# Two-layer block with SSM, two attentions, convolution and gated feed-forward

A Trainium2 kernel in raw Bass, and a series of changes to it. Each change is traced through the code, then its result is given.

The kernel runs a list of weight stages, each split into steps that `steps` emits singly or as a loop of two steps a turn. The scalar and vector engines split each weight slot into high and low parts in `WH` and `WL`, the tensor engine multiplies them into alternating PSUM bank pairs, and the scalar and vector engines evacuate the sums. Between these stages stand the SSM scan, the two attentions, the convolutions and the norms, which use fixed SBUF offsets that are reused over time. Counting semaphores such as `slot_done`, `bank_free`, `w_lo` and `ff_lo` order the engines, and a `Chain` orders instructions of one engine through its own semaphore.

## The inputs

The reference program's inputs, by name, type and shape:

~~~text
x: float32 [1, 512, 1024]
c: float32 [1, 1024]
w_ada: float32 [1024, 3072]
b_ada: float32 [3072]
norm_w: float32 [1024]
w_in: float32 [1024, 8472]
conv_w: float32 [4, 1280]
conv_b: float32 [1280]
dt_bias: float32 [16]
a_log: float32 [16]
d_skip: float32 [16]
ssm_norm_w: float32 [1024]
b_f: float32 [8]
b_gate: float32 [2048]
w_proj_ssm: float32 [1024, 1024]
w_proj_att: float32 [1024, 1024]
w_out: float32 [1024, 1024]
final_norm_w: float32 [1024]
p_2: float32 [2, 1, 512, 256]
a_pw1_w_2: float32 [1, 1024, 2048]
a_pw1_b_2: float32 [1, 2048]
a_dw_w_2: float32 [1, 31, 1024]
a_dw_b_2: float32 [1, 1024]
a_ln_g_2: float32 [1, 1024]
a_ln_b_2: float32 [1, 1024]
a_pw2_w_2: float32 [1, 1024, 1024]
a_pw2_b_2: float32 [1, 1024]
b_wq_2: float32 [1, 1024, 1024]
kv_wk_2: float32 [1024, 1024]
kv_wv_2: float32 [1024, 1024]
b_wo_2: float32 [1, 1024, 1024]
ln_mix_g_2: float32 [2, 1024]
ln_mix_b_2: float32 [2, 1024]
ffn_w_up_2: float32 [2, 1024, 2816]
ffn_w_gate_2: float32 [2, 1024, 2816]
ffn_conv_w_2: float32 [2, 3, 2816]
ffn_conv_b_2: float32 [2, 2816]
ffn_w_down_2: float32 [2, 2816, 1024]
ple_w_gate_2: float32 [2, 1024, 1024]
ple_w_proj_2: float32 [2, 256, 1024]
ln_ffn_g_2: float32 [2, 1024]
ln_ffn_b_2: float32 [2, 1024]
~~~

## The kernel

This version passes the check below. Parts that the changes do not touch are left out, as marked.

~~~python
from contextlib import ExitStack
import numpy as np
import concourse.bass as bass
from concourse import mybir
F32 = mybir.dt.float32
F32R = mybir.dt.float32r
BF16 = mybir.dt.bfloat16
ACT = mybir.ActivationFunctionType
ALU = mybir.AluOpType
AX_X = mybir.AxisListType.X
P = 128
D = 1024
T = 512
KC = D // P
NT = T // P
SSM_HEADS, SSM_P, SSM_N, SSM_GROUPS = 16, 64, 64, 2
SSM_INNER = SSM_HEADS * SSM_P
HPG = SSM_HEADS // SSM_GROUPS
CONV_K = 4
XBC = SSM_INNER + 2 * SSM_GROUPS * SSM_N
XBC_C = XBC // P
FOX_HEADS = 8
SB_HEADS, SB_DIM = 16, 64
DW_K = 31
PAD = DW_K - 1
FFN = 2816
FC = FFN // P
FCONV_K = 3
PLE = 256
PC = PLE // P
LN_EPS, RMS_EPS = 1e-5, 1e-6
ALPHA = float((2.0 * 2) ** 0.25)
NEG = -1e30
HALF_ULP = 2.0 ** -24
Z0 = 0
XBC0 = Z0 + SSM_INNER
DT0 = XBC0 + XBC
Q0 = DT0 + SSM_HEADS
K0 = Q0 + D
V0 = K0 + D
# ... lines 41 to 43 left out
SMALL = 32 + FOX_HEADS
DOWN_S = 3
STAGES = [("xbc", XBC_C // 2), ("z", 4), ("ssm_out", 8), ("q", 4), ("k", 4), ("v", 4), ("za", 4), ("att_out", 8),
# ... lines 47 to 54 left out
NSLOTS = _g
COUNT = dict(STAGES)
# ... lines 57 to 64 left out
NPAR = _c
class Step:
    def __init__(self, first, turn=0):
        self.first, self.turn = first, turn
    def val(self, mul=1, add=0):
        return mul * self.first + add + 2 * mul * self.turn
    def half(self, mul=1, add=0):
        return (mul * self.first + add) // 2 + mul * self.turn
    def odd(self, mul=1, add=0):
        return (mul * self.first + add) % 2
class Chain:
    def __init__(self, eng, sem):
        self.eng, self.sem, self.base, self.k = eng, sem, 0, 0
    def did(self, ins):
        ins.then_inc(self.sem, 1)
        self.k += 1
    def settle(self):
        self.eng.wait_ge(self.sem, self.base + self.k)
def steps(eng, chain, n, per, body, head=0, tail=0):
    tail += (n - head - tail) % 2
    begin = chain.base + chain.k if chain else 0
    def one(s):
        if chain:
            chain.base, chain.k = begin + s.val(per), 0
        body(s)
        assert not chain or chain.k == per, (chain.k, per)
    for i in range(head):
        one(Step(i))
    turns = (n - head - tail) // 2
    if turns > 0:
        with eng.Fori(0, turns) as t:
            for i in range(2):
                one(Step(head + i, t))
    for i in range(n - tail, n):
        one(Step(i))
    if chain:
        chain.base, chain.k = begin + per * n, 0
def build(nc, w, w_ada, w_small, w_ple, p_t, x_t, par, out):
    with ExitStack() as ctx:
        KB = 1024
        base = (nc.sbuf_base + 31) // 32 * 32
        def at(name, kb, shape, dt=F32):
            return nc.alloc_sbuf_tensor_at(name, shape, dt, offset=base + int(kb * KB))
        def sem(name):
            return ctx.enter_context(nc.semaphore(name))
        X = at("X", 0, [P, KC, T])
        H = at("H", 16, [P, KC, T], F32R)
        L = at("L", 32, [P, KC, T], F32R)
        RAW = at("RAW", 48, [P, 2, 16, P])
        WH = at("WH", 64, [P, 2, 16, P], F32R)
        WL = at("WL", 80, [P, 2, 16, P], F32R)
        A = 96
        TT = at("TT", 188, [P, 4, T])
        CS = at("CS", 196, [P, T])
        MISC = 198
        ADA = [at(f"ADA{k}", A + 12 * k if k < 7 else 32, [P, 3 * D]) for k in range(KC)]
        ADAS = at("ADAS", 16, [P, 3 * D])
        XN = at("XN", A + 36, [P, KC, T])
        XC = at("XC", A + 0, [P, XBC_C, T])
        CE = at("CE", A + 20, [P, HPG, T])
        XD = at("XD", A + 36, [P, NT, SSM_INNER])
        XDD = at("XDD", A + 52, [P, NT, SSM_INNER])
        ST = at("ST", A + 68, [P, 3, T])
        BTOK = at("BTOK", A + 74, [P, NT, P])
        CBM = at("CBM", A + 76, [P, 2, T])
        MT = at("MT", A + 80, [P, 2, T])
        SM = at("SM", A + 84, [P, 4, T])
        ZS = at("ZS", A + 36, [P, KC, T])
        YH = at("YH", A + 68, [P, KC, T], F32R)
        YL = at("YL", A + 20, [P, KC, T], F32R)
        P1 = at("P1", A + 36, [P, KC, T])
        QK = at("QK", A + 52, [P, 2 * KC, T])
        VT = at("VT", A + 20, [P, KC, T])
        VTOK = at("VTOK", A + 0, [P, NT, D])
        PT = at("PT", A + 84, [P, NT, T])
        ZA = at("ZA", A + 0, [P, KC, T])
        MH = at("MH", A + 0, [P, KC, T], F32R)
        ML = at("ML", A + 52, [P, KC, T], F32R)
        SBC = sum(T - P * k for k in range(NT))
        EX = [at(f"EX{i}", A + 36 + 5 * i, [P, SBC]) for i in range(2)]
        AT = [at("AT0", A + 46, [P, SBC]), at("AT1", A + 84, [P, SBC])]
        HC = at("HC", A + 0, [P, KC, PAD + T])
        CV = at("CV", A + 20, [P, KC, T])
        FH = at("FH", A + 0, [P, FC, T], F32R)
        FL = at("FL", A + 44, [P, FC, T], F32R)
        PPL = at("PPL", A + 16 + 1.5, [P, PC, T], F32R) if False else at("PPL", A + 88, [P, PC, T], F32R)
        PWR = at("PWR", A + 36, [P, PC, D])
        WPH = at("WPH", A + 44, [P, PC, D], F32R)
        WPL = at("WPL", A + 52, [P, PC, D], F32R)
        PR = at("PR", A + 60, [P, PC, T])
        PPH = at("PPH", A + 64, [P, PC, T], F32R)
        PAR = at("PAR", MISC, [P, NPAR])
        o = MISC + NPAR * 4 / KB
        o = int(o * 32 + 1) / 32
        def small(name, shape, dt=F32):
            nonlocal o
            t = at(name, o, shape, dt)
            n = int(np.prod(shape[1:])) * (2 if dt == BF16 else 4)
            o += (n + 31) // 32 * 32 / KB
            return t
        IDENT = small("IDENT", [P, P])
        TRI = small("TRI", [P, P])
        IDB = small("IDB", [P, P], BF16)
        M_FOX = small("M_FOX", [P, P], BF16)
        M_SB = small("M_SB", [P, P], BF16)
        M_SSM = small("M_SSM", [P, P], BF16)
        ADAV = small("ADAV", [P, 3 * KC])
        GX = small("GX", [P, KC])
        CSIL = small("CSIL", [P, KC])
        COLS = small("COLS", [P, 6])
        MEANC, ONEC, NEGC, EPS_LN, EPS_RMS, SGN = (COLS[:, i:i + 1] for i in range(6))
        STAT = small("STAT", [P, 3, NT * FOX_HEADS])
        TOK = small("TOK", [P, 3, NT, SSM_HEADS])
        EL = small("EL", [P, HPG, NT])
        AEXP = small("AEXP", [P, 1])
        assert base + o * KB <= nc.sbuf_usable_end, (o, (nc.sbuf_usable_end - base) / KB)
        SWR = at("SWR", A + 84, [P, KC, SMALL])
        SWH = at("SWH", A + 86, [P, KC, SMALL], F32R)
        SWL = at("SWL", A + 88, [P, KC, SMALL], F32R)
        PS = ctx.enter_context(nc.psum_tensor("PS", [P, 8, T], F32))
        NB, MB = PS[:, 4, :], PS[:, 5, :]
        def col(name, i=0, n=1):
            return PAR[:, PCOL[name] + i:PCOL[name] + i + n]
        def dcol(name, i):
            if isinstance(i, int):
                return col(name, i)
            return PAR[:, bass.ds(i + PCOL[name], 1)]
        def rows(t, i, n):
            return t[:, i:i + n, :] if isinstance(i, int) else t[:, bass.ds(i, n), :]
# ... lines 194 to 230 left out
        LN_OF = {N_CONV: 0, N_MIX0: 1, N_OUT0: 2, N_MIX1: 3, N_OUT1: 4}
# ... lines 232 to 235 left out
        SB_OFF = {0: 0, 1: T, 3: T + 3 * P, 2: 2 * T}
        block = ctx.enter_context(nc.Block())
        @block.gpsimd
        def _(pool):
# ... lines 240 to 243 left out
            own.did(nc.gpsimd.memset(M_SB[:], 0.0))
            own.did(nc.gpsimd.memset(M_SSM[:], 0.0))
            own.did(nc.gpsimd.memset(TRI[:], -1.0))
            for c, v in ((MEANC, 1.0 / D), (ONEC, 1.0), (NEGC, -1.0), (EPS_LN, LN_EPS), (EPS_RMS, RMS_EPS)):
                own.did(nc.gpsimd.memset(c, v))
            own.did(nc.gpsimd.memset(SGN[0:32], 1.0))
            own.settle()
            own.did(nc.gpsimd.memset(SGN[32:64], -1.0))
            own.settle()
            def select(t, op, fill, cm, step):
                nc.gpsimd.affine_select(out=t[:], in_=t[:], compare_op=op, fill=fill, base=0,
                                        pattern=[[step, P]], channel_multiplier=cm).then_inc(const_ready, 1)
            select(IDENT, ALU.not_equal, 1.0, 1, -1)
# ... lines 257 to 281 left out
        def _(pe):
            own = None
            def product(ps, wh, wl, xh, xl, start, stop):
                nc.tensor.matmul(ps, wh, xh, start=start, stop=False)
                nc.tensor.matmul(ps, wh, xl, start=False, stop=False)
                return nc.tensor.matmul(ps, wl, xh, start=False, stop=stop)
            def slot(s, stage, units, ready=None, last=True, mul=1, part=0, ks=KC, group=None):
                g0 = SLOT0[stage] + part
                p = s.odd(mul, g0)
                b = s.odd(1, GROUP0[stage])
                pe.wait_ge(w_lo, s.val(mul, g0 + 1))
                if part == 0 and not (isinstance(s.val(), int) and s.val(1, GROUP0[stage]) < 2):
                    pe.wait_ge(bank_free, s.val(1, GROUP0[stage] - 1))
                for k in range(ks):
                    if ready:
                        pe.wait_ge(ready[0], ready[1] + ready[2] * (k + 1))
                    for u, (xh, xl) in enumerate(units):
                        i = u * KC + k
                        mm = product(PS[:, 2 * b + u, :], WH[:, p, i, :], WL[:, p, i, :], xh[:, part * KC + k, :],
                                     xl[:, part * KC + k, :], part == 0 and k == 0, last and k == ks - 1)
                mm.then_inc(slot_done, 1)
            def gemm(stage, units, ready=None, pairs=False, head=0):
                def one(s):
                    first = isinstance(s.val(), int) and s.val() == 0
                    slot(s, stage, units, ready if first else None)
                steps(pe, None, COUNT[stage], 0, one, head=1 if ready else head)
            hl, ylh = (H, L), (YH, YL)
            def norm(n):
                for m in range(KC):
                    pe.wait_ge(sq_ready, KC * n + m + 1)
                    nc.tensor.matmul(NB, MEANC.to_broadcast([P, P]), TT[:, m % 2, :], start=m == 0,
                                     stop=m == KC - 1).then_inc(sq_used, 1)
            def mean(n):
                pe.wait_ge(sum_ready, LN_OF[n] + 1)
                nc.tensor.matmul(MB, MEANC.to_broadcast([P, P]), TT[:, 2, :], start=True,
                                 stop=True).then_inc(mean_ready, 1)
            pe.wait_ge(const_ready, 6)
            norm(N_X)
# ... lines 320 to 328 left out
            def xt(i):
                c, half = divmod(i, 2)
                if i >= 2:
                    pe.wait_ge(xt_used, i - 1)
                for j in range(4):
                    mm = nc.tensor.transpose(PS[:, 6 + i % 2, j * P:(j + 1) * P],
                                             XC[:, 4 * half + j, c * P:(c + 1) * P], IDENT[:])
                mm.then_inc(xt_ps, 1)
            pe.wait_ge(xc_ready, COUNT["xbc"])
            xt(0)
            xt(1)
# ... lines 340 to 380 left out
            def seg(h):
                if h < 2:
                    pe.wait_ge(e_exp, HPG - 1 + h)
                else:
                    pe.wait_ge(seg_ready, h - 1)
                ps = PS[:, 6 + h % 2, :]
                nc.tensor.matmul(ps, IDENT[0:SSM_HEADS, h:h + 1].to_broadcast([SSM_HEADS, P]), CS[0:SSM_HEADS, :],
                                 start=True, stop=False)
                nc.tensor.matmul(ps, IDB[:], M_SSM[:].unsqueeze(1).to_broadcast([P, NT, P]), start=False,
                                 stop=True).then_inc(seg_ps, 1)
            def y(h):
                i, u = divmod(h, 2)
                g, r = divmod(h, HPG)
                pe.wait_ge(mt_ready, h + 1)
                if u == 0 and i >= 2:
                    pe.wait_ge(y_used, i - 1)
                if h == 0:
                    pe.wait_ge(st_ready, NT - 1)
                    pe.wait_ge(ce_ready, HPG)
                for c in range(NT):
                    cc = slice(c * P, (c + 1) * P)
                    ps = PS[u * 64:u * 64 + 64, 4 + i % 2, cc]
                    mm = nc.tensor.matmul(ps, XD[:, c, h * 64:h * 64 + 64], MT[:, h % 2, cc], start=c == 0,
                                          stop=True, skip_group_check=True)
                    if c:
                        mm = nc.tensor.matmul(ps, ST[g * 64:g * 64 + 64, c - 1, r * 64:r * 64 + 64],
                                              CE[g * 64:g * 64 + 64, r, cc], start=False, stop=True,
                                              skip_group_check=True)
                mm.then_inc(y_ps, 1)
            seg(0)
# ... lines 411 to 419 left out
            def v_tokens(n0, done):
                pe.wait_ge(bank_free, done)
                for m in range(KC):
                    if m >= 2:
                        pe.wait_ge(vtok_ready, n0 + m - 1)
                    for c in range(NT):
                        mm = nc.tensor.transpose(PS[:, 4 + m % 2, c * P:(c + 1) * P], VT[:, m, c * P:(c + 1) * P],
                                                 IDENT[:])
                    mm.then_inc(vt_ps, 1)
            v_tokens(0, GROUP0["v"] + COUNT["v"])
            def logits(i):
                h, qb = divmod(i, NT)
                n = (qb + 1) * P
                if i < 2:
                    pe.wait_ge(vtok_ready, KC)
                else:
                    pe.wait_ge(p_exp, i - 1)
                ps = PS[:, 4 + i % 2, :]
                nc.tensor.matmul(ps[:, qb * P:n], IDB[:], M_FOX[:], start=True, stop=False, skip_group_check=True)
                nc.tensor.matmul(ps[:, 0:n], QK[:, h, qb * P:n], QK[:, KC + h, 0:n], start=False, stop=False,
                                 skip_group_check=True)
                nc.tensor.matmul(ps[:, 0:n], IDENT[32:32 + FOX_HEADS, 32 + h:33 + h].to_broadcast([FOX_HEADS, P]),
                                 CS[32:32 + FOX_HEADS, 0:n], start=False, stop=True,
                                 skip_group_check=True).then_inc(lg_ready, 1)
            def turn(i):
                h, qb = divmod(i, NT)
                pe.wait_ge(pn_ready, i + 1)
                if i:
                    pe.wait_ge(pt_ready, i)
                for kc in range(qb + 1):
                    mm = nc.tensor.transpose(PS[:, 6, kc * P:(kc + 1) * P], TT[:, i % 2, kc * P:(kc + 1) * P], IDENT[:])
                mm.then_inc(tr_ready, 1)
            def values(h):
                pe.wait_ge(pt_ready, NT * (h + 1))
                if h:
                    pe.wait_ge(ot_ready, h)
                for kc in range(NT):
                    mm = nc.tensor.matmul(PS[:, 7, kc * P:T], VTOK[:, kc, h * P:(h + 1) * P], PT[:, kc, kc * P:T],
                                          start=kc == 0, stop=True, skip_group_check=True)
                mm.then_inc(pv_done, 1)
            n = NT * FOX_HEADS
            for i in range(n + 2):
                if i < n:
                    logits(i)
                if 1 <= i <= n:
                    turn(i - 1)
                if i >= 2 and (i - 2) % NT == NT - 1:
                    values((i - 2) // NT)
            gemm("za", (hl, hl))
            gemm("att_out", (ylh, hl), (ya_lo, COUNT["za"] - 1, 0) if False else None) if False else None
            pe.wait_ge(ya_lo, COUNT["za"])
            gemm("att_out", (ylh, hl))
            pe.wait_ge(mg_lo, COUNT["att_out"])
            gemm("w_out", ((MH, ML), (MH, ML)))
            norm(N_FINAL)
            gemm("pw1", (hl, hl), (h_ready, KC * N_FINAL, 1))
# ... lines 476 to 478 left out
            def feed_forward(layer, n_mix, n_out):
# ... lines 480 to 493 left out
                gemm(f"up{layer}", (hl, hl))
                pe.wait_ge(ff_lo, FC * (layer + 1))
                down = f"down{layer}"
                def one(s):
                    for part in range(DOWN_S):
                        slot(s, down, ((FH, FL), (FH, FL)), last=part == DOWN_S - 1, mul=DOWN_S, part=part,
                             ks=min(KC, FC - part * KC))
# ... lines 501 to 507 left out
            def zs(h):
# ... lines 509 to 513 left out
                    pe.wait_ge(a_ready, h - 1)
                flat = PS[:, 4 * (h % 2):4 * (h % 2) + 3, :].rearrange("p b t -> p (b t)")
                for kc in (0, 1, 3, 2):
                    w = T - kc * P
                    reg = flat[:, SB_OFF[kc]:SB_OFF[kc] + w]
                    nc.tensor.matmul(reg, QK[r, KC + c, kc * P:(kc + 1) * P], QK[r, c, kc * P:T], start=kc != 3,
                                     stop=True, skip_group_check=True)
                    mm = nc.tensor.matmul(reg[:, 0:P], IDB[:], M_SB[:], start=False, stop=True, skip_group_check=True)
                mm.then_inc(sz_ps, 1)
            def tri(h):
                pe.wait_ge(sp_ready, h + 1)
                flat = PS[:, 4 * (h % 2):4 * (h % 2) + 3, :].rearrange("p b t -> p (b t)")
                ex = EX[h % 2]
                for kc in range(NT):
                    w = T - kc * P
                    mm = nc.tensor.matmul(flat[:, SB_OFF[kc]:SB_OFF[kc] + w], TRI[:], ex[:, SB_OFF[kc]:SB_OFF[kc] + w],
                                          start=False, stop=True, skip_group_check=True)
                    for jc in range(kc + 1, NT):
                        wj = T - jc * P
                        o = SB_OFF[kc] + (jc - kc) * P
                        mm = nc.tensor.matmul(flat[:, o:o + wj], NEGC.to_broadcast([P, P]),
                                              ex[:, SB_OFF[jc]:SB_OFF[jc] + wj], start=False, stop=True,
                                              skip_group_check=True)
                mm.then_inc(tri_done, 1)
            def sb_values(h):
                pb = (h % 2) * 64
                pe.wait_ge(a_ready, h + 1)
                if h >= 2:
                    pe.wait_ge(so_ready, h - 1)
                for kc in range(NT):
                    mm = nc.tensor.matmul(PS[pb:pb + 64, 4 * (h % 2) + 3, kc * P:T], VTOK[:, kc, h * 64:h * 64 + 64],
                                          AT[h % 2][:, SB_OFF[kc]:SB_OFF[kc] + T - kc * P], start=kc == 0,
                                          stop=True, skip_group_check=True)
                mm.then_inc(sb_pv, 1)
            for i in range(SB_HEADS + 2):
                if i < SB_HEADS:
                    zs(i)
                if 1 <= i <= SB_HEADS:
                    tri(i - 1)
# ... lines 553 to 557 left out
        def _(act):
            own = Chain(act, act_own)
            a = nc.scalar.activation
            def split_hi(s, mul, g):
                if isinstance(s.val(), int) and s.val(mul, g) >= NSLOTS:
                    return
                p = s.odd(mul, g)
                act.wait_ge(raw_in[p], 16 * s.half(mul, g) + 16)
                if not (isinstance(s.val(), int) and s.val(mul, g) < 2):
                    act.wait_ge(slot_done, s.val(mul, g - 1))
                a(WH[:, p], RAW[:, p], ACT.Copy).then_inc(w_hi, 1)
            def slots(stage, body, per=0, tail=0, head=0):
                g0 = SLOT0[stage]
                def one(s):
                    split_hi(s, 1, g0 + 1)
                    body(s, s.odd(1, GROUP0[stage]))
                steps(act, own, COUNT[stage], per, one, tail=tail, head=head)
            def evacuated(s, stage):
                act.wait_ge(slot_done, s.val(1, SLOT0[stage] + 1))
            def squares(n, src, ready=None):
                for m in range(KC):
                    if ready:
                        act.wait_ge(ready[0], ready[1] + m + 1)
                    if KC * n + m >= 2:
                        act.wait_ge(sq_used, KC * n + m - 1)
                    a(TT[:, m % 2, :], src[:, m, :], ACT.Square).then_inc(sq_ready, 1)
                act.wait_ge(sq_used, KC * (n + 1))
                a(TT[:, 2, :], NB, ACT.Sqrt, bias=EPS_LN if n in LN_OF else EPS_RMS).then_inc(std_ready, 1)
            def norm_hi(n, dst, hi, bias=None, func=ACT.Identity):
                for m in range(KC):
                    act.wait_ge(t_ready, KC * n + m + 1)
                    if bias is None:
                        a(hi[:, m, :], dst[:, m, :], ACT.Copy).then_inc(hi_ready, 1)
                    else:
                        a(hi[:, m, :], dst[:, m, :], func, bias=bias(m))
                        a(dst[:, m, :], dst[:, m, :], func, bias=bias(m)).then_inc(hi_ready, 1)
# ... lines 594 to 604 left out
            act.wait_ge(ada_ready, 1)
            norm_hi(N_X, XN, H, lambda m: ADAV[:, m:m + 1])
            def xbc(s, p):
                act.wait_ge(bank_free, s.val(1, GROUP0["xbc"] + 1))
                xc = rows(XC, s.val(2), 2)
                a(xc, xc, ACT.Silu).then_inc(xc_ready, 1)
            slots("xbc", xbc)
            act.wait_ge(dt_u, 2)
            a(SM[0:SMALL, 1, :], SM[0:SMALL, 1, :], ACT.Exp).then_inc(dt_e, 1)
            act.wait_ge(dt_w, 1)
            a(SM[0:SMALL, 3, :], SM[0:SMALL, 2, :], ACT.Ln).then_inc(dt_l, 1)
            act.wait_ge(bt_ps, 1)
            a(BTOK[:].rearrange("p c n -> p (c n)"), PS[:, 4, :], ACT.Copy).then_inc(bt_ready, 1)
# ... lines 618 to 629 left out
            def z(s, p):
                evacuated(s, "z")
                act.wait_ge(bank_free, s.val(1, GROUP0["z"]))
                a(rows(ZS, s.val(2), 2), PS[:, 2 * p:2 * p + 2, :], ACT.Silu).then_inc(bank_free, 1)
            act.wait_ge(y_ps, SSM_HEADS)
            slots("z", z)
            squares(N_SSM, XC, (yz_ready, 0))
            norm_hi(N_SSM, XC, YH)
            def gates(stage, bias0, name):
                def body(s, p):
                    evacuated(s, stage)
                    a(TT[:, p, :], PS[:, 2 * p + 1, :], ACT.Sigmoid,
                      bias=dcol(name, s.val(1, bias0))).then_inc(sig_ready, 1)
                return body
            slots("ssm_out", gates("ssm_out", 0, "b_gate"))
            def copies(stage, dst, m0, scale):
                def body(s, p):
                    evacuated(s, stage)
                    act.wait_ge(bank_free, s.val(1, GROUP0[stage]))
                    a(rows(dst, s.val(2, m0), 2), PS[:, 2 * p:2 * p + 2, :], ACT.Copy,
                      scale=scale).then_inc(bank_free, 1)
                slots(stage, body)
            copies("q", QK, 0, float(P ** -0.5))
            copies("k", QK, KC, 1.0)
            copies("v", VT, 0, 1.0)
            def p_turned(i):
                h, qb = divmod(i, NT)
                act.wait_ge(tr_ready, i + 1)
                if qb == 0 and h:
                    act.wait_ge(pv_done, h)
                a(PT[:, 0:qb + 1, qb * P:(qb + 1) * P],
                  PS[:, 6, 0:(qb + 1) * P].rearrange("p (k q) -> p k q", q=P), ACT.Copy).then_inc(pt_ready, 1)
            n = NT * FOX_HEADS
            for i in range(n + 1):
# ... lines 664 to 670 left out
                if i:
                    p_turned(i - 1)
            def za(s, p):
                evacuated(s, "za")
                act.wait_ge(bank_free, s.val(1, GROUP0["za"]))
                a(rows(ZA, s.val(2), 2), PS[:, 2 * p:2 * p + 2, :], ACT.Silu).then_inc(bank_free, 1)
                act.wait_ge(ya_ready, s.val(1, 1))
                a(rows(YH, s.val(2), 2), rows(QK, s.val(2), 2), ACT.Copy).then_inc(ya_hi, 1)
            slots("za", za)
            def att_out(s, p):
                gates("att_out", KC, "b_gate")(s, p)
                act.wait_ge(mg_ready, s.val(1, 1))
                a(rows(MH, s.val(), 1), rows(P1, s.val(), 1), ACT.Copy).then_inc(mg_hi, 1)
            slots("att_out", att_out)
            slots("w_out", lambda s, p: None)
            squares(N_FINAL, X, (bank_free_x, 0)) if False else None
            act.wait_ge(bank_free, GROUP0["w_out"] + COUNT["w_out"])
            squares(N_FINAL, X)
            norm_hi(N_FINAL, X, H)
            def load_ple(layer):
                act.dma_start(PWR[:], w_ple[layer]).then_inc(ple_in, 16)
                act.dma_start(PR[:], p_t[layer]).then_inc(ple_in, 16)
            def split_ple_hi(layer):
                act.wait_ge(ple_in, 32 * (layer + 1))
                a(WPH[:], PWR[:], ACT.Copy)
                a(PPH[:], PR[:], ACT.Copy).then_inc(ple_hi, 1)
# ... lines 697 to 702 left out
            def feed_forward(layer, n_mix, n_out):
                squares(n_mix, X, (cen_ready, KC * LN_OF[n_mix]))
                norm_hi(n_mix, X, H, lambda m: col("mix_b", KC * layer + m))
                gate = f"gate{layer}"
                def gate_body(s, p):
                    evacuated(s, gate)
                    act.wait_ge(bank_free, s.val(1, GROUP0[gate]))
                    a(TT[:, 0:2, :], PS[:, 2 * p:2 * p + 2, :], ACT.Sigmoid).then_inc(sig_ready, 1)
                slots(gate, gate_body)
                up = f"up{layer}"
                def up_body(s, p):
                    act.wait_ge(gc_ready, s.val(1, FC * layer + 1))
                    a(TT[:, p, :], TT[:, 3, :], ACT.Silu).then_inc(sl_ready, 1)
                    act.wait_ge(bank_free, s.val(1, GROUP0[up] + 1))
                    a(rows(FH, s.val(), 1), TT[:, 3:4, :], ACT.Copy).then_inc(ff_hi, 1)
                slots(up, up_body)
                down = f"down{layer}"
                def down_one(s):
                    for part in range(DOWN_S):
                        split_hi(s, DOWN_S, SLOT0[down] + part + 1)
# ... lines 723 to 729 left out
            for i in range(SB_HEADS + 1):
                if i < SB_HEADS:
# ... lines 732 to 739 left out
                    own.settle()
                    a(ex[:], ex[:], ACT.Ln, bias=1.0).then_inc(sz_exp, 1)
                if i:
                    h = i - 1
# ... lines 744 to 749 left out
            for m in range(KC):
                a(YH[:, m, :], QK[:, m, :], ACT.Copy).then_inc(so_hi, 1)
            act.wait_ge(so_lo, KC)
            load_ple(1)
# ... lines 754 to 760 left out
        def _(dve):
# ... lines 762 to 764 left out
            def split_lo(s, mul, g):
                if isinstance(s.val(), int) and s.val(mul, g) >= NSLOTS:
                    return
                p = s.odd(mul, g)
                dve.wait_ge(w_hi, s.val(mul, g + 1))
                v.tensor_tensor(WL[:, p], RAW[:, p], WH[:, p].bitcast(F32), ALU.subtract).then_inc(w_lo, 1)
            def slots(stage, body, per=0, tail=0, head=0):
                g0 = SLOT0[stage]
                def one(s):
                    split_lo(s, 1, g0 + 1)
                    body(s, s.odd(1, GROUP0[stage]))
                steps(dve, own, COUNT[stage], per, one, tail=tail, head=head)
            def evacuated(s, stage, mul=1, more=0):
                dve.wait_ge(slot_done, s.val(mul, SLOT0[stage] + 1 + more))
            def free(s, stage, ins):
                ins.then_inc(bank_free, 1)
            def earlier_free(s, stage):
                dve.wait_ge(bank_free, s.val(1, GROUP0[stage]))
            def norm_out(n, src, dst, g, hi=None, lo=None):
                dve.wait_ge(std_ready, n + 1)
                own.did(v.reciprocal(acc, acc))
                own.settle()
                def low(m):
                    dve.wait_ge(hi_ready, KC * n + m + 1)
                    v.tensor_tensor(lo[:, m, :], dst[:, m, :], hi[:, m, :].bitcast(F32),
                                    ALU.subtract).then_inc(h_ready, 1)
# ... lines 791 to 797 left out
            def center(n, src):
                dve.wait_ge(mean_ready, LN_OF[n] + 1)
                for m in range(KC):
                    v.tensor_tensor(src[:, m, :], src[:, m, :], MB, ALU.subtract).then_inc(cen_ready, 1)
# ... lines 802 to 823 left out
            norm_out(N_X, X, XN, lambda m: GX[:, m:m + 1], H, L)
            def xbc(s, p):
                evacuated(s, "xbc")
                for tap in range(CONV_K):
# ... lines 828 to 845 left out
            R = slice(0, SMALL)
# ... lines 847 to 850 left out
                            ALU.mult).then_inc(dt_u, 1)
            dve.wait_ge(dt_u, 1)
            v.scalar_tensor_tensor(E, U, -1.0, U, ALU.mult, ALU.min).then_inc(dt_u, 1)
            dve.wait_ge(dt_e, 1)
            v.tensor_scalar(W1, E, 1.0, None, ALU.add).then_inc(dt_w, 1)
            dve.wait_ge(dt_w, 1)
            own.did(v.tensor_scalar(T0, W1, -1.0, HALF_ULP, ALU.add, ALU.max))
            own.did(v.tensor_scalar(T1, W1, 1.0, None, ALU.is_equal))
            own.settle()
            own.did(v.reciprocal(T0, T0))
            own.did(v.tensor_tensor(T1, T1, E, ALU.mult))
            own.settle()
            own.did(v.tensor_tensor(T0, T0, E, ALU.mult))
# ... lines 864 to 871 left out
            S = slice(0, SSM_HEADS)
# ... lines 873 to 883 left out
            v.tensor_tensor(SM[S, 1, :].rearrange("h (c t) -> h c t", c=NT),
                            cs[:, :, P - 1:P].to_broadcast([SSM_HEADS, NT, P]), cs, ALU.subtract).then_inc(dt_x, 1)
            dve.wait_ge(dt_d, 1)
            v.tensor_tensor(SM[S, 1, :], SM[S, 1, :], SM[S, 3, :], ALU.mult).then_inc(dt_rows, 1)
# ... lines 888 to 897 left out
                def scaled(dst, which):
                    return v.tensor_tensor(dst[:, c, fs].rearrange("p (h d) -> p h d", d=SSM_P), ps,
                                           TOK[:, which, c, hs].unsqueeze(2).to_broadcast([P, 8, SSM_P]), ALU.mult)
# ... lines 901 to 919 left out
            def seg(h):
                dve.wait_ge(seg_ps, h + 1)
                if h >= 2:
                    dve.wait_ge(y_ps, h - 1)
                v.tensor_tensor(MT[:, h % 2, :].rearrange("p (c t) -> p c t", c=NT),
                                PS[:, 6 + h % 2, :].rearrange("p (c t) -> p c t", c=NT),
                                TOK[:, 0, :, h:h + 1].to_broadcast([P, NT, P]), ALU.subtract).then_inc(seg_ready, 1)
            dve.wait_ge(cb_ready, 2)
            seg(0)
# ... lines 929 to 943 left out
            slots("z", lambda s, p: None)
            dve.wait_ge(bank_free, GROUP0["z"] + COUNT["z"])
            for m in range(KC):
                v.tensor_tensor(XC[:, m, :], XC[:, m, :], ZS[:, m, :], ALU.mult).then_inc(yz_ready, 1)
            dve.wait_ge(yz_ready, KC)
            norm_out(N_SSM, XC, XC, lambda m: col("ssm_norm_w", m), YH, YL)
            def ssm_out(s, p):
                earlier_free(s, "ssm_out")
                dve.wait_ge(sig_ready, s.val(1, SIG0["ssm_out"] + 1))
                free(s, "ssm_out", v.tensor_tensor(rows(P1, s.val(), 1), PS[:, 2 * p:2 * p + 1, :], TT[:, p:p + 1, :],
                                                   ALU.mult))
# ... lines 955 to 957 left out
            def v_tokens(n0):
                for m in range(KC):
                    dve.wait_ge(vt_ps, n0 + m + 1)
                    v.tensor_copy(VTOK[:, :, m * P:(m + 1) * P],
                                  PS[:, 4 + m % 2, :].rearrange("p (c f) -> p c f", c=NT)).then_inc(vtok_ready, 1)
# ... lines 963 to 986 left out
            def za(s, p):
                dve.wait_ge(bank_free, s.val(1, GROUP0["za"] + 1))
                q = rows(QK, s.val(2), 2)
                v.tensor_tensor(q, q, rows(ZA, s.val(2), 2), ALU.mult).then_inc(ya_ready, 1)
                dve.wait_ge(ya_hi, s.val(1, 1))
                v.tensor_tensor(rows(YL, s.val(2), 2), q, rows(YH, s.val(2), 2).bitcast(F32),
                                ALU.subtract).then_inc(ya_lo, 1)
            slots("za", za)
            def att_out(s, p):
                earlier_free(s, "att_out")
                dve.wait_ge(sig_ready, s.val(1, SIG0["att_out"] + 1))
                ins = v.tensor_tensor(TT[:, p:p + 1, :], PS[:, 2 * p:2 * p + 1, :], TT[:, p:p + 1, :], ALU.mult)
                free(s, "att_out", ins)
                dve.wait_ge(bank_free, s.val(1, GROUP0["att_out"] + 1))
                p1 = rows(P1, s.val(), 1)
                v.tensor_tensor(p1, p1, TT[:, p:p + 1, :], ALU.add).then_inc(mg_ready, 1)
                dve.wait_ge(mg_hi, s.val(1, 1))
                v.tensor_tensor(rows(ML, s.val(), 1), p1, rows(MH, s.val(), 1).bitcast(F32),
                                ALU.subtract).then_inc(mg_lo, 1)
            slots("att_out", att_out)
            def w_out(s, p):
                evacuated(s, "w_out")
                for u in range(2):
                    x = rows(X, s.val(2, u), 1)
                    m = s.val(2, u + 2 * KC)
                    g = ADAV[:, m:m + 1] if isinstance(m, int) else ADAV[:, bass.ds(m, 1)]
                    ins = v.scalar_tensor_tensor(x, PS[:, 2 * p + u:2 * p + u + 1, :], g, x, ALU.mult, ALU.add)
                free(s, "w_out", ins)
# ... lines 1015 to 1017 left out
            def pw1(s, p):
                dve.wait_ge(sig_ready, s.val(1, SIG0["pw1"] + 1))
                free(s, "pw1", v.scalar_tensor_tensor(rows(HC, s.val(), 1)[:, :, PAD:PAD + T],
                                                      PS[:, 2 * p:2 * p + 1, :], dcol("pw1_b", s.val()),
                                                      TT[:, p:p + 1, :], ALU.add, ALU.mult))
                dve.wait_ge(bank_free, s.val(1, GROUP0["pw1"] + 1))
                cv, hc = rows(CV, s.val(), 1), rows(HC, s.val(), 1)
                for k in range(DW_K):
# ... lines 1026 to 1044 left out
            def split_ple_lo(layer):
                dve.wait_ge(ple_hi, layer + 1)
                own.did(v.tensor_tensor(WPL[:], PWR[:], WPH[:].bitcast(F32), ALU.subtract))
                v.tensor_tensor(PPL[:], PR[:], PPH[:].bitcast(F32), ALU.subtract).then_inc(ple_lo, 1)
            split_ple_lo(0)
            own.did(v.memset(acc, 0.0))
            own.settle()
            def sums(s, last=None):
                for u in range(2):
                    own.settle()
                    own.did(v.tensor_tensor(acc, acc, X[:, s.val(2, u), :] if isinstance(s.val(), int) else
                                            rows(X, s.val(2, u), 1).rearrange("p a t -> p (a t)"), ALU.add))
            def added(stage, mul=1, more=0, first=1.0):
                def body(s, p):
                    evacuated(s, stage, mul, more)
                    x = rows(X, s.val(2), 2)
                    ps = PS[:, 2 * p:2 * p + 2, :]
                    if first == 1.0:
                        ins = v.tensor_tensor(x, x, ps, ALU.add)
                    else:
                        ins = v.scalar_tensor_tensor(x, x, first, ps, ALU.mult, ALU.add)
                    free(s, stage, ins)
                    dve.wait_ge(bank_free, s.val(1, GROUP0[stage] + 1))
                    sums(s)
                return body
            slots("pw2", added("pw2"), per=2)
            def ln_front(n):
                own.settle()
                v.tensor_copy(X[:, 0, 0:1], X[:, 0, 0:1]).then_inc(sum_ready, 1)
                center(n, X)
            def feed_forward(layer, n_mix, n_out, g_out):
# ... lines 1076 to 1078 left out
                def gate_body(s, p):
                    dve.wait_ge(sig_ready, s.val(1, SIG0[gate] + 1))
                    dve.wait_ge(pg_ready, s.val(1, COUNT[gate] * layer + 1))
                    own.did(v.tensor_tensor(TT[:, 0:2, :], TT[:, 0:2, :], PS[:, 4 + 2 * p:6 + 2 * p, :], ALU.mult))
                    own.settle()
                    x = rows(X, s.val(2), 2)
                    free(s, gate, v.scalar_tensor_tensor(x, x, ALPHA, TT[:, 0:2, :], ALU.mult, ALU.add))
                slots(gate, gate_body, per=1)
                up = f"up{layer}"
                def up_body(s, p):
                    evacuated(s, up)
                    gate_ps = PS[:, 2 * p + 1:2 * p + 2, :]
                    c = TT[:, 3:4, :]
                    dve.wait_ge(ff_lo, s.val(1, FC * layer))
                    for d in range(FCONV_K):
                        w_ = dcol("fconv_w", s.val(1, (layer * FCONV_K + FCONV_K - 1 - d) * FC))
                        if d == 0:
                            own.did(v.tensor_scalar(c, gate_ps, w_, dcol("fconv_b", s.val(1, layer * FC)), ALU.mult,
                                                    ALU.add))
                            own.settle()
                        else:
# ... lines 1100 to 1103 left out
                            else:
                                own.did(ins)
                                own.settle()
                    dve.wait_ge(sl_ready, s.val(1, FC * layer + 1))
                    free(s, up, v.tensor_tensor(c, TT[:, p:p + 1, :], PS[:, 2 * p:2 * p + 1, :], ALU.mult))
                    dve.wait_ge(ff_hi, s.val(1, FC * layer + 1))
                    v.tensor_tensor(rows(FL, s.val(), 1), c, rows(FH, s.val(), 1).bitcast(F32),
                                    ALU.subtract).then_inc(ff_lo, 1)
                slots(up, up_body, per=FCONV_K - 1)
                own.did(v.memset(acc, 0.0))
                down = f"down{layer}"
                def down_one(s):
                    for part in range(DOWN_S):
                        split_lo(s, DOWN_S, SLOT0[down] + part + 1)
                    added(down, DOWN_S, DOWN_S - 1)(s, s.odd(1, GROUP0[down]))
# ... lines 1119 to 1128 left out
            for i in range(SB_HEADS + 2):
                if i < SB_HEADS:
                    flat = PS[:, 4 * (i % 2):4 * (i % 2) + 3, :].rearrange("p b t -> p (b t)")[:, 0:SBC]
                    dve.wait_ge(sz_exp, i + 1)
                    v.scalar_tensor_tensor(EX[i % 2][:], flat, 0.0, EX[i % 2][:], ALU.max, ALU.add).then_inc(sp_ready, 1)
                if i >= 2:
                    h = i - 2
                    pb = (h % 2) * 64
                    dve.wait_ge(sb_pv, h + 1)
                    v.tensor_copy(QK[pb:pb + 64, h // 2, :], PS[pb:pb + 64, 4 * (h % 2) + 3, :]).then_inc(so_ready, 1)
            for m in range(KC):
                dve.wait_ge(so_hi, m + 1)
                v.tensor_tensor(YL[:, m, :], QK[:, m, :], YH[:, m, :].bitcast(F32), ALU.subtract).then_inc(so_lo, 1)
            own.did(v.memset(acc, 0.0))
            slots("wo", added("wo", first=ALPHA), per=2)
            split_ple_lo(1)
            feed_forward(1, N_MIX1, N_OUT1, lambda m: col("out_g", KC + m))
def _unit(w, m, k0=0):
    blk = w[k0 * P:(k0 + KC) * P, m * P:(m + 1) * P]
    if blk.shape[0] < KC * P:
        blk = np.concatenate([blk, np.zeros((KC * P - blk.shape[0], P), w.dtype)])
    return blk.reshape(KC, P, P).transpose(1, 0, 2)
# ... lines 1151 to 1161 left out
    def ffn(layer):
        return [pairs(i["ple_w_gate_2"][layer]), both(i["ffn_w_up_2"][layer], i["ffn_w_gate_2"][layer]),
                down(i["ffn_w_down_2"][layer])]
# ... lines 1165 to 1185 left out
def kernel(**inputs):
# ... lines 1187 to 1204 left out
    aps = [nc.dram_tensor(k, a.shape, F32, kind="ExternalInput").ap() for k, a in arrays.items()]
    out = nc.dram_tensor("out", (P, KC, T), F32, kind="ExternalOutput").ap()
# ... lines 1207 to 1210 left out
~~~

## The check

Each version is built for the chip and then run in the instruction-level simulator with its race detector on. The run must end, and the outputs must be finite and agree with the reference within bounds. A version can fail by a data race (a PSUM bank conflict among them), a semaphore race, a deadlock, NaN or inf, wrong values, a read of memory that it has not written, or a refusal by the build. The simulator fills memory that was never written with NaN and refuses most reads of bytes that still belong to an earlier tile.

## Change 1, to the kernel above

~~~diff
--- before.py
+++ after.py
@@ -517,8 +517,8 @@
                     w = T - kc * P
                     reg = flat[:, SB_OFF[kc]:SB_OFF[kc] + w]
                     nc.tensor.matmul(reg, QK[r, KC + c, kc * P:(kc + 1) * P], QK[r, c, kc * P:T], start=kc != 3,
-                                     stop=True, skip_group_check=True)
-                    mm = nc.tensor.matmul(reg[:, 0:P], IDB[:], M_SB[:], start=False, stop=True, skip_group_check=True)
+                                     stop=False, skip_group_check=True)
+                    mm = nc.tensor.matmul(reg[:, 0:P], IDB[:], M_SB[:], start=False, stop=False, skip_group_check=True)
                 mm.then_inc(sz_ps, 1)
             def tri(h):
                 pe.wait_ge(sp_ready, h + 1)
@@ -527,7 +527,7 @@
                 for kc in range(NT):
                     w = T - kc * P
                     mm = nc.tensor.matmul(flat[:, SB_OFF[kc]:SB_OFF[kc] + w], TRI[:], ex[:, SB_OFF[kc]:SB_OFF[kc] + w],
-                                          start=False, stop=True, skip_group_check=True)
+                                          start=False, stop=False, skip_group_check=True)
                     for jc in range(kc + 1, NT):
                         wj = T - jc * P
                         o = SB_OFF[kc] + (jc - kc) * P
~~~

The change sets `stop=False` on both matmuls in `zs` and on the `TRI` matmul in `tri`, leaving `stop=True` in these two functions only on the `NEGC` matmuls. Two things are to be checked: whether the engines may read `flat` after `sz_ps` while its accumulation groups carry no stop, and whether the `kc == 3` region, which no `NEGC` matmul starts from in its own turn, holds its full sum at `tri_done`.

`zs` issues eight matmuls, and `mm.then_inc(sz_ps, 1)` hangs on the last, the `M_SB` product of `kc == 2`. The flag `stop` is `last_mm`. The Trainium skill's PSUM page says that matmuls complete in program order, that an attached increment fires on completion, that `last_mm` has no observable effect, and that a synchronised read inside a group is allowed. All eight results are therefore readable at `sz_ps`. `tri` adds nothing before `pe.wait_ge(sp_ready, h + 1)`, which follows the vector engine's read of `flat`.

Region 3 holds columns 896 to 1023, in one bank with region 1 at 512 to 895. The order `(0, 1, 3, 2)` puts region 1's start first; it clears the bits of the whole bank, so region 3's first product overwrites, and `M_SB` and `TRI` then add. For `kc == 3` the range `range(kc + 1, NT)` is empty, so the `mm` that raises `tri_done` is region 3's own `TRI` matmul. Its sum has landed when the increment fires.

Verdict: it passes the check.

Result: the version passed the check.

## Change 2, to the kernel above

~~~diff
--- before.py
+++ after.py
@@ -147,7 +147,7 @@
         CV = at("CV", A + 20, [P, KC, T])
         FH = at("FH", A + 0, [P, FC, T], F32R)
         FL = at("FL", A + 44, [P, FC, T], F32R)
-        PPL = at("PPL", A + 16 + 1.5, [P, PC, T], F32R) if False else at("PPL", A + 88, [P, PC, T], F32R)
+        PPL = at("PPL", A + 88, [P, PC, T], F32R)
         PWR = at("PWR", A + 36, [P, PC, D])
         WPH = at("WPH", A + 44, [P, PC, D], F32R)
         WPL = at("WPL", A + 52, [P, PC, D], F32R)
@@ -300,11 +300,11 @@
                         mm = product(PS[:, 2 * b + u, :], WH[:, p, i, :], WL[:, p, i, :], xh[:, part * KC + k, :],
                                      xl[:, part * KC + k, :], part == 0 and k == 0, last and k == ks - 1)
                 mm.then_inc(slot_done, 1)
-            def gemm(stage, units, ready=None, pairs=False, head=0):
+            def gemm(stage, units, ready=None):
                 def one(s):
                     first = isinstance(s.val(), int) and s.val() == 0
                     slot(s, stage, units, ready if first else None)
-                steps(pe, None, COUNT[stage], 0, one, head=1 if ready else head)
+                steps(pe, None, COUNT[stage], 0, one, head=2 if stage == "xbc" else 1 if ready else 0)
             hl, ylh = (H, L), (YH, YL)
             def norm(n):
                 for m in range(KC):
@@ -466,7 +466,6 @@
                 if i >= 2 and (i - 2) % NT == NT - 1:
                     values((i - 2) // NT)
             gemm("za", (hl, hl))
-            gemm("att_out", (ylh, hl), (ya_lo, COUNT["za"] - 1, 0) if False else None) if False else None
             pe.wait_ge(ya_lo, COUNT["za"])
             gemm("att_out", (ylh, hl))
             pe.wait_ge(mg_lo, COUNT["att_out"])
@@ -608,7 +607,7 @@
                 act.wait_ge(bank_free, s.val(1, GROUP0["xbc"] + 1))
                 xc = rows(XC, s.val(2), 2)
                 a(xc, xc, ACT.Silu).then_inc(xc_ready, 1)
-            slots("xbc", xbc)
+            slots("xbc", xbc, head=2)
             act.wait_ge(dt_u, 2)
             a(SM[0:SMALL, 1, :], SM[0:SMALL, 1, :], ACT.Exp).then_inc(dt_e, 1)
             act.wait_ge(dt_w, 1)
@@ -683,7 +682,6 @@
                 a(rows(MH, s.val(), 1), rows(P1, s.val(), 1), ACT.Copy).then_inc(mg_hi, 1)
             slots("att_out", att_out)
             slots("w_out", lambda s, p: None)
-            squares(N_FINAL, X, (bank_free_x, 0)) if False else None
             act.wait_ge(bank_free, GROUP0["w_out"] + COUNT["w_out"])
             squares(N_FINAL, X)
             norm_hi(N_FINAL, X, H)
@@ -706,7 +704,6 @@
                 gate = f"gate{layer}"
                 def gate_body(s, p):
                     evacuated(s, gate)
-                    act.wait_ge(bank_free, s.val(1, GROUP0[gate]))
                     a(TT[:, 0:2, :], PS[:, 2 * p:2 * p + 2, :], ACT.Sigmoid).then_inc(sig_ready, 1)
                 slots(gate, gate_body)
                 up = f"up{layer}"
@@ -1089,7 +1086,8 @@
                     evacuated(s, up)
                     gate_ps = PS[:, 2 * p + 1:2 * p + 2, :]
                     c = TT[:, 3:4, :]
-                    dve.wait_ge(ff_lo, s.val(1, FC * layer))
+                    if not (isinstance(s.val(), int) and s.val(1, layer) == 0):
+                        dve.wait_ge(ff_lo, s.val(1, FC * layer))
                     for d in range(FCONV_K):
                         w_ = dcol("fconv_w", s.val(1, (layer * FCONV_K + FCONV_K - 1 - d) * FC))
                         if d == 0:
@@ -1109,7 +1107,7 @@
                     dve.wait_ge(ff_hi, s.val(1, FC * layer + 1))
                     v.tensor_tensor(rows(FL, s.val(), 1), c, rows(FH, s.val(), 1).bitcast(F32),
                                     ALU.subtract).then_inc(ff_lo, 1)
-                slots(up, up_body, per=FCONV_K - 1)
+                slots(up, up_body, per=FCONV_K - 1, head=1)
                 own.did(v.memset(acc, 0.0))
                 down = f"down{layer}"
                 def down_one(s):
~~~

The change removes dead code, peels leading steps of `xbc` and `up`, skips one initial `ff_lo` wait, and drops the `bank_free` wait in the scalar engine's `gate_body`. Two things are to be checked: whether each `Sigmoid` into `TT[:, 0:2, :]` comes after the vector engine's last use of the previous step's values, and whether `steps` with `head=1` keeps the `up` parity and `own` counts right.

The vector engine's last use of `TT[:, 0:2, :]` in a gate step is the `scalar_tensor_tensor` into `x`, whose `free` raises `bank_free`. Take steps 0 and 1. Step 1's `Sigmoid` now waits only for `slot_done`. The tensor engine's slot for step 1 waits for `bank_free` at `GROUP0[gate]`, a count that step 0's `free` comes on top of, and for `w_lo`, raised by the `split_lo` ahead of `body` in the vector engine's step 0. The product into `TT[:, 0:2, :]` and its reader follow that split, and `split_hi` waits only for `raw_in` and `slot_done`. So step 1's `Sigmoid` may write the pair while step 0 still reads it: a data race.

`up` has `FC` = 22 steps. With `head=1` the tail is 1 and there are 10 turns: step 0, steps 1 to 20, step 21. `odd` follows the index, and `chain.base` is `begin` plus twice the index, ending at 44 more. The guard skips only a wait for zero. That place holds, but the gate order is lost.

Verdict: it fails with a data race.

Result: the version failed with a data race.

~~~text
RaceCondition: Single-core race (core 0)
WRITE(TT_55) without proper synchronization with prior op READ(TT_55) which is DVE instruction #789, but this WRITE is only synchronized with DVE instructions through #787.
Prior Instruction I-9463 : DVE TensorScalarPtr out=[dt.float32@X_49_set:R[DVE_tmp_9461][[4096, 128], [1, 1024]]] in=[dt.float32@X_49_set:R[DVE_tmp_9461][[4096, 128], [1, 1024]], 1.4142135623730951, dt.float32@TT_55_set:[[2048, 128], [1, 1024]]] op0=AluOpType.mult reverse0=False op1=AluOpType.add reverse1=False apply_transpose=False is_tensor_scalar_addr=False is_scalar_tensor_tensor=True is_tensor_tensor_scan=False negate_second_output=False  update:S[bank_free]++1
[cut]
~~~

## Change 3, to the kernel above

~~~diff
--- before.py
+++ after.py
@@ -1089,7 +1089,6 @@
                     evacuated(s, up)
                     gate_ps = PS[:, 2 * p + 1:2 * p + 2, :]
                     c = TT[:, 3:4, :]
-                    dve.wait_ge(ff_lo, s.val(1, FC * layer))
                     for d in range(FCONV_K):
                         w_ = dcol("fconv_w", s.val(1, (layer * FCONV_K + FCONV_K - 1 - d) * FC))
                         if d == 0:
~~~

The change removes the `ff_lo` wait that preceded the convolution taps in the vector engine's `up_body`. Two things are to be checked: whether the first `tensor_scalar` into `c` is ordered after the previous step's subtraction into `FL` has read `c`, and whether the scalar engine's copy of `TT[:, 3:4, :]` into `FH` is complete before `c` is rewritten.

The subtraction into `FL` closes each step of `up_body`; it reads `c` and raises `ff_lo`. The next step's first write of `c` is the `tensor_scalar` for `d == 0`. Ahead of it now stand `split_lo`'s wait for `w_hi` and the `slot_done` wait of `evacuated(s, up)`. `w_hi` comes from the scalar engine's `split_hi`, which waits for `raw_in` and `slot_done`. The slot itself needs `w_lo` and an older `bank_free`, both raised before that subtraction. The only printed waiter left on `ff_lo` is `pe.wait_ge(ff_lo, FC * (layer + 1))`, after all 22 steps. A later place in the vector engine's queue is no proof of completion, so the write of `c` has no order against the earlier read.

The scalar engine's copy into `FH` raises `ff_hi`, and the vector engine waits for it, `s.val(1, FC * layer + 1)`, before the subtraction. Everything later on that engine follows the copy, so this reader is safe. The vector engine's own read of `c` is the one left unordered, which is a data race.

Verdict: it fails with a data race.

Result: the version failed with a data race.

~~~text
RaceCondition: Single-core race (core 0)
WRITE(TT_55) without proper synchronization with prior op READ(TT_55) which is DVE instruction #804, but this WRITE is only synchronized with DVE instructions through #803.
Prior Instruction I-9483 : DVE TensorTensor out=[dt.float32r@FL_94_set:R[DVE_tmp_9490][[11264, 128], [1, 512]]] in=[dt.float32@TT_55_set+1536:[[2048, 128], [1, 512]], dt.float32@FH_93_set:R[DVE_tmp_9488][[11264, 128], [1, 512]]] op=AluOpType.subtract  update:S[ff_lo]++1
[cut]
~~~

## Change 4, to the kernel above

~~~diff
--- before.py
+++ after.py
@@ -527,12 +527,12 @@
                 for kc in range(NT):
                     w = T - kc * P
                     mm = nc.tensor.matmul(flat[:, SB_OFF[kc]:SB_OFF[kc] + w], TRI[:], ex[:, SB_OFF[kc]:SB_OFF[kc] + w],
-                                          start=False, stop=True, skip_group_check=True)
+                                          start=False, stop=False, skip_group_check=True)
                     for jc in range(kc + 1, NT):
                         wj = T - jc * P
                         o = SB_OFF[kc] + (jc - kc) * P
                         mm = nc.tensor.matmul(flat[:, o:o + wj], NEGC.to_broadcast([P, P]),
-                                              ex[:, SB_OFF[jc]:SB_OFF[jc] + wj], start=False, stop=True,
+                                              ex[:, SB_OFF[jc]:SB_OFF[jc] + wj], start=False, stop=False,
                                               skip_group_check=True)
                 mm.then_inc(tri_done, 1)
             def sb_values(h):
~~~

The change sets `stop=False` on both matmuls in `tri`, while the matmuls in `zs` keep `stop=True`. Two things are to be checked: whether the scalar engine may read the sums in `flat` after `tri_done` when the last matmuls on them carry no stop, and whether the `start` flags in a later `zs` on the same banks begin every region afresh.

The four turns of `kc` in `tri` issue 4, 3, 2 and 1 matmuls. The tenth is the `TRI` product of `kc == 3`, since `range(kc + 1, NT)` is then empty, and `mm.then_inc(tri_done, 1)` hangs on it. The Trainium skill's PSUM page says that matmuls complete in program order, that an attached increment fires on completion, and that `last_mm`, which `stop` sets, behaves like no flag. At `tri_done` all ten results are in PSUM, and a reader behind that semaphore sees them.

Heads `h` and `h + 2` share three banks, and `zs` reuses them behind `pe.wait_ge(a_ready, h - 1)`. Regions 0, 1 and 2 begin at columns 0, 512 and 1024, one in each 512-column bank. Each has `start` set and covers 128 partitions, so the written bits of all three banks are cleared whatever the earlier head left. Region 3, at 896 to 1023, has no start, but the order `(0, 1, 3, 2)` issues it after region 1 has cleared their bank, so it overwrites. Here the missing stop carries nothing over.

Verdict: it passes the check.

Result: the version passed the check.

## Change 5, to the kernel above

~~~diff
--- before.py
+++ after.py
@@ -300,11 +300,11 @@
                         mm = product(PS[:, 2 * b + u, :], WH[:, p, i, :], WL[:, p, i, :], xh[:, part * KC + k, :],
                                      xl[:, part * KC + k, :], part == 0 and k == 0, last and k == ks - 1)
                 mm.then_inc(slot_done, 1)
-            def gemm(stage, units, ready=None, pairs=False, head=0):
+            def gemm(stage, units, ready=None):
                 def one(s):
                     first = isinstance(s.val(), int) and s.val() == 0
                     slot(s, stage, units, ready if first else None)
-                steps(pe, None, COUNT[stage], 0, one, head=1 if ready else head)
+                steps(pe, None, COUNT[stage], 0, one, head=2 if stage == "xbc" else 1 if ready else 0)
             hl, ylh = (H, L), (YH, YL)
             def norm(n):
                 for m in range(KC):
@@ -466,7 +466,6 @@
                 if i >= 2 and (i - 2) % NT == NT - 1:
                     values((i - 2) // NT)
             gemm("za", (hl, hl))
-            gemm("att_out", (ylh, hl), (ya_lo, COUNT["za"] - 1, 0) if False else None) if False else None
             pe.wait_ge(ya_lo, COUNT["za"])
             gemm("att_out", (ylh, hl))
             pe.wait_ge(mg_lo, COUNT["att_out"])
@@ -608,7 +607,7 @@
                 act.wait_ge(bank_free, s.val(1, GROUP0["xbc"] + 1))
                 xc = rows(XC, s.val(2), 2)
                 a(xc, xc, ACT.Silu).then_inc(xc_ready, 1)
-            slots("xbc", xbc)
+            slots("xbc", xbc, head=2)
             act.wait_ge(dt_u, 2)
             a(SM[0:SMALL, 1, :], SM[0:SMALL, 1, :], ACT.Exp).then_inc(dt_e, 1)
             act.wait_ge(dt_w, 1)
@@ -683,7 +682,6 @@
                 a(rows(MH, s.val(), 1), rows(P1, s.val(), 1), ACT.Copy).then_inc(mg_hi, 1)
             slots("att_out", att_out)
             slots("w_out", lambda s, p: None)
-            squares(N_FINAL, X, (bank_free_x, 0)) if False else None
             act.wait_ge(bank_free, GROUP0["w_out"] + COUNT["w_out"])
             squares(N_FINAL, X)
             norm_hi(N_FINAL, X, H)
@@ -1089,7 +1087,8 @@
                     evacuated(s, up)
                     gate_ps = PS[:, 2 * p + 1:2 * p + 2, :]
                     c = TT[:, 3:4, :]
-                    dve.wait_ge(ff_lo, s.val(1, FC * layer))
+                    if not (isinstance(s.val(), int) and s.val(1, layer) == 0):
+                        dve.wait_ge(ff_lo, s.val(1, FC * layer))
                     for d in range(FCONV_K):
                         w_ = dcol("fconv_w", s.val(1, (layer * FCONV_K + FCONV_K - 1 - d) * FC))
                         if d == 0:
~~~

The change removes dead statements and unused `gemm` parameters, peels two `xbc` steps on the tensor and scalar engines, and guards the `ff_lo` wait in `up_body`. Two things are to be checked: whether the peeled `xbc` steps keep the slot parity and semaphore counts that the other engines expect, and whether the guard still leaves an `ff_lo` wait wherever `c` is reused.

`COUNT["xbc"]` is 10 // 2 = 5. With `head=2` the tail is (5 - 2) % 2 = 1 and one turn remains: steps 0 and 1 alone, 2 and 3 in the loop, 4 as tail. `val` gives the index and `odd` its parity, because a turn adds 2. The tensor engine still raises `slot_done` five times, and the scalar engine raises `w_hi` and `xc_ready` five times each, the count in `pe.wait_ge(xc_ready, COUNT["xbc"])`. The integer `xbc` steps skip a `bank_free` or `slot_done` wait only for a group or slot index below 2, where its target is zero or less. Step 0 remains the integer that the `ready` test needs.

The vector engine calls `slots(up, up_body, per=FCONV_K - 1)` without a head, and `FC` = 22 steps are even, so all run in 11 turns. There `s.val()` contains the loop variable and is no `int`; the guard never skips. Step s of a layer waits for `ff_lo` at 22 * layer + s, so every earlier subtraction has read `c`. The deleted calls stood behind `if False`.

Verdict: it passes the check.

Result: the version passed the check.
